# A change to a kernel

A Trainium2 kernel in Tile. Each change is traced through the code before it is run; then its result is given, and at the end why.

## The inputs

From the reference program:

~~~python
D_MODEL = 2048
BATCH = 1
SEQ = 256
DEPTH = 1
HEAD_DIM = 128
N_Q_HEADS = D_MODEL // HEAD_DIM
N_KV_HEADS = N_Q_HEADS // 4
Q_PER_KV = N_Q_HEADS // N_KV_HEADS
ATTN_WIDTH = N_Q_HEADS * HEAD_DIM
KV_WIDTH = N_KV_HEADS * HEAD_DIM
AXIS_ROPE_DIM = HEAD_DIM // 2
ROPE_THETA = 10000.0
Q_BLOCK = 128
FOURIER_GROUPS = 8
FOURIER_GROUP_DIM = 128
FOURIER_WIDTH = FOURIER_GROUPS * FOURIER_GROUP_DIM
N_BRANCHES = 2
IN_WIDTH = ATTN_WIDTH + 2 * KV_WIDTH + FOURIER_WIDTH + N_BRANCHES * D_MODEL
SPLIT_POINTS = [ATTN_WIDTH, ATTN_WIDTH + KV_WIDTH, ATTN_WIDTH + 2 * KV_WIDTH,
                ATTN_WIDTH + 2 * KV_WIDTH + FOURIER_WIDTH]
D_FF = ((8 * D_MODEL // 3 + 255) // 256) * 256
MACARON_WEIGHT = 0.5
GRID_W = 64
EPS = 1e-6
kernel_name = "hybrid_gated_fnet_axial_gqa_macaron"
_drawn_inputs = setup_inputs
def setup_inputs(seed: int = 0) -> dict:
    key = jax.random.key(seed)
    ks = jax.random.split(key, 21)
    def w(k, shape, fan_in):
        return jax.random.normal(k, shape, jnp.float32) * (fan_in ** -0.5)
    def gain(k, shape):
        return 1.0 + 0.05 * jax.random.normal(k, shape, jnp.float32)
    L = DEPTH
    return {
        "x": jax.random.normal(ks[0], (BATCH, SEQ, D_MODEL), jnp.float32),
        "ffn1_pre_g": gain(ks[1], (L, D_MODEL)),
        "ffn1_w_gate": w(ks[2], (L, D_MODEL, D_FF), D_MODEL),
        "ffn1_w_up": w(ks[3], (L, D_MODEL, D_FF), D_MODEL),
        "ffn1_w_down": w(ks[4], (L, D_FF, D_MODEL), D_FF),
        "ffn1_post_g": gain(ks[5], (L, D_MODEL)),
        "mix_pre_g": gain(ks[6], (L, D_MODEL)),
        "w_in": w(ks[7], (L, D_MODEL, IN_WIDTH), D_MODEL),
        "b_gate": 0.1 * jax.random.normal(ks[8], (L, N_BRANCHES, D_MODEL), jnp.float32),
        "q_norm_g": gain(ks[9], (L, HEAD_DIM)),
        "k_norm_g": gain(ks[10], (L, HEAD_DIM)),
        "w_attn_o": w(ks[11], (L, ATTN_WIDTH, D_MODEL), ATTN_WIDTH),
        "w_fourier": w(ks[12], (L, FOURIER_WIDTH, D_MODEL), FOURIER_WIDTH),
        "w_out": w(ks[13], (L, D_MODEL, D_MODEL), D_MODEL),
        "mix_post_g": gain(ks[14], (L, D_MODEL)),
        "ffn2_pre_g": gain(ks[15], (L, D_MODEL)),
        "ffn2_w_gate": w(ks[16], (L, D_MODEL, D_FF), D_MODEL),
        "ffn2_w_up": w(ks[17], (L, D_MODEL, D_FF), D_MODEL),
        "ffn2_w_down": w(ks[18], (L, D_FF, D_MODEL), D_FF),
        "ffn2_post_g": gain(ks[19], (L, D_MODEL)),
    }
def setup_inputs(seed=0):
    import zlib
    import numpy as np
    out = dict(_drawn_inputs(seed))
    spreads = {}
    factors = {'q_norm_g': 8.0, 'k_norm_g': 8.0, 'ffn2_post_g': 3.685}
    for name, (base, spread) in spreads.items():
        noise = np.random.default_rng([zlib.crc32(name.encode()), seed]).standard_normal(out[name].shape)
        drawn = base * np.exp(spread * noise) if base else spread * noise
        out[name] = __import__('jax').numpy.asarray(drawn.astype(out[name].dtype))
    for name, factor in factors.items():
        out[name] = (out[name] * factor).astype(out[name].dtype)
    return out
~~~

## The kernel

This version passes the check below. Parts that the changes do not touch are left out, as marked.

~~~python
import math
from contextlib import ExitStack
import numpy as np
import concourse.bass as bass
import concourse.tile as tile
from concourse import mybir
from concourse._compat import with_exitstack
F32 = mybir.dt.float32
F32R = mybir.dt.float32r
BF16 = mybir.dt.bfloat16
I32 = mybir.dt.int32
AF = mybir.ActivationFunctionType
ALU = mybir.AluOpType
AX = mybir.AxisListType
P = 128
D = 2048
S = 256
NT = S // P
KD = D // P
F = 5632
NB = 512
CK = 4
CW = CK * NB
HD = 128
NH = 16
NKV = 4
GROUPS = 8
GH = GROUPS // 2
HW = 64
OW = GH * (HW - 1)
PO = 2 * (HW - 1)
NS = 2 * GH
EW = OW + NS
NYR = 72
EPS = 1e-6
QSCALE = HD ** -0.5
WP = 2
# ... lines 38 to 50 stand in the diff
@with_exitstack
def encoder_layer(
    ctx: ExitStack,
    tc: tile.TileContext,
    x, xgT,
    f1_gate, f1_up, f1_gu, f1_down, f1_post,
    mix_pre, w_in, w_f, b_gate, q_g, k_g, w_ao, w_fo, w_fn, w_out, mix_post,
    f2_pre, f2_gate, f2_up, f2_gu, f2_down, f2_post,
    rope_cos, rope_sin, dft_pos, dft_ch, dft_ones, dft_mid, ident_in,
    out,
):
    nc = tc.nc
    pool = lambda name, bufs, **k: ctx.enter_context(tc.tile_pool(name=name, bufs=bufs, **k))
    const = pool("const", 1)
# ... lines 65 to 70 stand in the diff
    sm = pool("sm", 8)
    pmm = pool("pmm", 5, space=bass.MemoryType.PSUM)
    ptr = pool("ptr", 3, space=bass.MemoryType.PSUM)
# ... lines 74 to 81 stand in the diff
        return wk.tile(shape or [P, NB], F32R, tag="wk", name=name)
    def small(name, n):
        if n < 4:
            return sm.tile([P, n], F32, tag="sm" + str(n), name=name)
        return sm.tile([P, 5], F32, tag="sm5", name=name)[:, 0:n]
    latest = {}
    def split(hi, lo, src):
        a = A.activation(hi, src, AF.Copy)
        v = V.tensor_tensor(out=lo, in0=src, in1=hi.bitcast(F32), op=ALU.subtract)
        latest["A"], latest["V"] = a.ins, v.ins
    def mm3(ps, lh, ll, rh, rl, first, last, onto=False):
        T.matmul(ps, lh, rh, start=first, stop=False, skip_group_check=onto)
        T.matmul(ps, lh, rl, start=False, stop=False, skip_group_check=onto)
        return T.matmul(ps, ll, rh, start=False, stop=last, skip_group_check=onto)
    ident = const.tile([P, P], F32, name="ident")
    def piece(src, k0, n, pools=None):
        shape, part = [P, WP, NB], slice(0, n)
        raw = wraw.tile(shape, F32, tag="raw", name="raw")[:, part, :]
        load(raw, src.rearrange("p (k c) -> p k c", k=CK)[:, k0:k0 + n, :])
        pl, th, tl = pools or (wring, "hi", "lo")
        hi = pl.tile(shape, F32R, tag=th, name="whi")[:, part, :]
        lo = pl.tile(shape, F32R, tag=tl, name="wlo")[:, part, :]
        split(hi, lo, raw)
        return [(hi[:, k, :], lo[:, k, :]) for k in range(n)]
    def pieces(src, spare=None):
# ... lines 107 to 117 stand in the diff
            split(hi, lo, raw[:])
            return [(hi[:, j, :], lo[:, j, :]) for j in range(WP)]
        return [lambda k0=k0: part(k0) for k0 in range(0, CK, WP)]
    def weights(src, spare=None):
        return [t for load_part in pieces(src, spare) for t in load_part()]
    def rsqrt_steps(ssq, n, inv, name, mult=1.0, pre=None):
        up = (8.0 / 3.0 / mult) ** 2
        a, y, t, w, q, z, t2, w2, r = (small(name + c, n) for c in "aytwqzuvr")
        i = sm.tile([P, n], I32, tag="smi" + str(n), name=name + "i")
        if pre is None:
            yield r, V.tensor_scalar(out=a[:], in0=ssq, scalar1=inv * up, scalar2=EPS * up, op0=ALU.mult, op1=ALU.add)
        else:
            yield r, V.scalar_tensor_tensor(out=a[:], in0=ssq, scalar=inv * up, in1=pre, op0=ALU.mult, op1=ALU.add)
        yield r, V.tensor_scalar(out=i[:], in0=a[:].bitcast(I32), scalar1=1, scalar2=None, op0=ALU.logical_shift_right)
        yield r, V.tensor_scalar(out=y[:].bitcast(I32), in0=i[:], scalar1=-1.0, scalar2=float(0x5F3759DF),
                                 op0=ALU.mult, op1=ALU.add)
        yield r, V.tensor_tensor(out=t[:], in0=y[:], in1=y[:], op=ALU.mult)
        yield r, V.tensor_tensor(out=w[:], in0=t[:], in1=a[:], op=ALU.mult)
        yield r, V.scalar_tensor_tensor(out=q[:], in0=w[:], scalar=-10.0 / 3.0, in1=w[:], op0=ALU.add, op1=ALU.mult)
        yield r, V.scalar_tensor_tensor(out=z[:], in0=q[:], scalar=5.0, in1=y[:], op0=ALU.add, op1=ALU.mult)
        yield r, V.tensor_tensor(out=t2[:], in0=z[:], in1=z[:], op=ALU.mult)
        yield r, V.scalar_tensor_tensor(out=w2[:], in0=t2[:], scalar=-0.5 * 9.0 / 64.0, in1=a[:],
                                        op0=ALU.mult, op1=ALU.mult)
        yield r, V.scalar_tensor_tensor(out=r[:], in0=w2[:], scalar=1.5, in1=z[:], op0=ALU.add, op1=ALU.mult)
    def rsqrt(*args, **kw):
        for r, _ in rsqrt_steps(*args, **kw):
            pass
        return r
    def transpose4(src, hi_dst, lo_dst):
        pt = ptr.tile([P, 4, P], F32, tag="tr", name="pt")
        for j in range(4):
            T.transpose(pt[:, j, :], src[:, j * P:(j + 1) * P], ident[:])
        split(hi_dst, lo_dst, pt[:])
    def new_chunk(name):
# ... lines 152 to 158 stand in the diff
        step = KD / (len(between) + 1)
        done = 0
        for kg in range(KD // CK):
            wt = weights(w[nb, kg])
            for k in range(CK):
                kk = kg * CK + k
                while at and kk >= at[0][0]:
                    with tc.issue_after(mm.ins):
                        at.pop(0)[1]()
                if done < len(between) and kk >= (done + 1) * step:
                    if between[done]:
                        with tc.issue_after(mm.ins):
                            between[done]()
                    done += 1
                for t in range(NT):
                    mm = mm3(ps[t][:], u[t][0][:, kk, :], u[t][1][:, kk, :], *wt[k], kk == 0, kk == KD - 1)
        return ps
    def row_part(ch, wt, t, cb, y, first=False, part=slice(0, NB), onto=False):
        ps = pmm.tile([P, NB], F32, tag="mm", name="pr")[:, part]
        ts = slice(t * P, (t + 1) * P)
# ... lines 179 to 190 left out
    def row_block(ch, w, rb, y, first, between=(), inside={}):
# ... lines 192 to 201 left out
    def row_blocks(chs, w, rb, y, between=()):
# ... lines 203 to 206 left out
            ps = [pmm.tile([P, NB], F32, tag="mm", name="pr") for _ in range(NT)]
# ... lines 208 to 216 left out
    def last_rows(ch, w, rb, y, norm, nxt=None, w_next=None):
        ws = [weights(w[rb, cb], spare=SPARE[cb]) for cb in range(D // NB)]
# ... lines 219 to 234 left out
        wn = [part() for part in parts[0]]
# ... lines 236 to 247 left out
        ps = [pmm.tile([P, NB], F32, tag="mm", name="pc") for _ in range(NT)]
# ... lines 249 to 288 left out
            turn_behind(mm, 1, 1)
            give(1, 3)
            turn_behind(mm, 1, 2, 3)
# ... lines 292 to 301 stand in the diff
        def __init__(self, y, h, g_post, half, store=None):
            self.y, self.h, self.g, self.half, self.store = y, h, g_post, half, store
            ends = [0, 512, 1024, 1536, 1792, D] if store else range(0, D + 1, NB)
            self.parts = [(a, b - a) for a, b in zip(ends, ends[1:])]
            self.ssq = [small(f"ssq{t}", len(self.parts)) for t in range(NT)]
            self.pre, self.c = {}, {}
        def part(self, a, i):
            lo, n = self.parts[i]
            return a[:, lo:lo + n]
        def block(self, t, i, ps):
            y = self.part(self.y[t], i)
            junk = work("junk", [P, self.parts[i][1]])
            sq = A.activation(junk[:], ps, AF.Square, accum_out=self.ssq[t][:, i:i + 1])
            if self.store:
                A.activation(y, ps, AF.Copy)
                nc.gpsimd.tensor_tensor(out=y, in0=y, in1=self.part(self.g, i), op=ALU.mult)
                return
            m = V.tensor_tensor(out=y, in0=ps, in1=self.part(self.g, i), op=ALU.mult)
            tc.add_manual_dep(m.ins, sq.ins.name, mybir.DependencyInfo(mybir.DependencyClass.Sync, mybir.DependencyReason.DATA),
                              reason="one reader of a PSUM bank at a time")
        def sums(self, t):
            up = (8.0 / 3.0 / self.half) ** 2
            tot = small("tot", 1)
            V.tensor_reduce(out=tot[:], in_=self.ssq[t][:, 0:len(self.parts) - 1], axis=AX.X, op=ALU.add)
            self.pre[t] = small("pre", 1)
            V.tensor_scalar(out=self.pre[t][:], in0=tot[:], scalar1=up / D, scalar2=EPS * up, op0=ALU.mult, op1=ALU.add)
        def scale(self, t, beside=()):
            beside = iter(beside)
            last = self.ssq[t][:, len(self.parts) - 1:len(self.parts)]
            for self.c[t], _ in rsqrt_steps(last, 1, 1.0 / D, "c", self.half, pre=self.pre[t][:]):
# ... lines 332 to 334 left out
        def add(self, t, i):
# ... lines 336 to 340 left out
    class NextInput:
        def __init__(self, y, h, g_pre):
            self.y, self.h, self.g = y, h, g_pre
            self.u, self.rs, self.ssq = {}, {}, {}
# ... lines 345 to 365 left out
    class Forms:
        def __init__(self, u, rs):
            self.u, self.rs, self.seven, self.plain = u, rs, {}, {}
            self.rooms, self.used, self.size, self.full = [], 0, 0, 0
# ... lines 370 to 377 left out
                        rest = xpool.tile([P, 4, P], F32R, tag="xt", name="frest")
# ... lines 379 to 394 left out
        def chunk(self, kg):
            ks = slice(kg * CK, (kg + 1) * CK)
            a = chunk.tile([P, CK, S], F32, tag="ch_hi", name="un")
# ... lines 398 to 401 left out
            for q in range(CK // 2):
                pair = kg * CK // 2 + q
                if pair in BY_SEVEN:
                    f = chunk.tile([P, 7, P], F32, tag="ch_lo", name="sf")
                    k0, k1 = 2 * q, 2 * q + 1
                    a11, a12, a21, a22 = a[:, k0, 0:P], a[:, k1, 0:P], a[:, k0, P:S], a[:, k1, P:S]
# ... lines 408 to 414 left out
                else:
                    four = self.put(a[:, 2 * q:2 * q + 2, :].rearrange("p k (t c) -> p (k t) c", t=NT))
                    for i in range(2):
                        self.plain[2 * pair + i] = four[NT * i:NT * i + NT]
    turn = {"n": 0, "more": False}
    def ring(src):
# ... lines 421 to 427 stand in the diff
            lo = wring.tile([P, WP, NB], F32R, tag="lo", name="wlo")
        split(hi[:, 0:n, :], lo[:, 0:n, :], src)
        return [(hi[:, i, :], lo[:, i, :]) for i in range(n)]
    def raw_piece(src, i):
        raw = wraw.tile([P, WP, NB], F32, tag="raw", name="raw")
        load(raw[:], src.rearrange("p (i k c) -> p i k c", k=WP, c=NB)[:, i])
        return raw
    class Line:
        def __init__(self):
            self.queue, self.held = [], False
        def feed(self, ready, use, *then, hold=False):
            while len(self.queue) >= RING + RING_B8 * turn["more"]:
                self.next()
            self.queue.append([ready, use, then, hold])
            if not self.held:
                self.prepare()
# ... lines 444 to 448 left out
        def next(self):
# ... lines 450 to 453 left out
            for work_ in then:
                work_()
        def end(self):
            while self.queue:
                self.next()
# ... lines 459 to 479 stand in the diff
            while len(self.ready) <= SUMS_AHEAD and self.todo:
                self.fetch()
            return self.ready.pop(0)
    def swiglu(line, forms, w, sums_, hs, behind={}):
        ps, begun, x = {}, set(), {}
        def mul(n, a, b, last=False, onto=False):
            if n not in ps:
                ps[n] = ptr.tile([P, NB], F32, tag="tr", name="pc") if n in ("p5", "p7", "p1") else \
                    pmm.tile([P, NB], F32, tag="mm", name="pc")
            mm3(ps[n][:], *a, *b, n not in begun, last, onto)
            begun.add(n)
        def raw(pair, i):
            return raw_piece(w[pair // 2], pair % 2 * 2 + i)
        def plain(pair, i, *then, hold=False):
            def use(b):
                for t in range(NT):
# ... lines 496 to 502 stand in the diff
                x[out] = work(out)
            V.tensor_tensor(out=x[out][:], in0=ps[a][:], in1=x[b][:], op=op)
        def copy():
            x["x1"] = work("x1")
            A.activation(x["x1"][:], ps["p1"][:], AF.Copy)
        def silu(t):
            g = x["x" + "12"[t]]
            A.activation(g[:], g[:], AF.Silu)
        def times(t):
# ... lines 512 to 547 stand in the diff
                seven(b)
                if b in behind:
                    behind[b]()
    def row_line(line, ch, w, rb, y, way, ahead):
        first = way == "set"
# ... lines 553 to 556 left out
        def place(cb, t):
            pool, tag = rooms.get((cb, t), (pmm, "mm"))
            ps[cb, t] = pool.tile([P, NB], F32, tag=tag, name="pr")
# ... lines 560 to 589 left out
    def ffn(u, rs, wg, wu, wgu, wd, yname, tail, gate0, w_next=None, early=()):
        nblk = F // NB
        forms = Forms(u, rs)
# ... lines 593 to 616 left out
        line = Line()
        sums_ = Sums(wgu, nblk - PLAIN)
        end = []
# ... lines 620 to 636 left out
        norm, nxt = end
# ... lines 638 to 640 left out
    A.activation(warm[:], warm[:], AF.Silu)
    zero = wk.tile([P, NB], BF16, tag="wk", name="zero")
    V.memset(zero[:], 0.0)
    idle = [pmm.tile([P, NB], F32, tag="mm", name="idle") for _ in range(5)]
    for i in range(WARM):
# ... lines 646 to 651 stand in the diff
            wt = piece(f1_gate[0, kk // CK], kk % CK, n)
            xt = xpool.tile([P, 2, S + 1], F32, tag="xt", name="xt")[:, 0:n, :]
            load(xt, xgT[:, kk:kk + n, :])
            xv = xt[:, :, 0:S].rearrange("p k (t c) -> p k t c", t=NT)
# ... lines 656 to 665 left out
    def root_of_x(t):
        xt = big(f"x{t}")
        load(xt[:], x[t * P:(t + 1) * P, :])
        junk = big("junk8")
        ssq = small("ssx", 1)
        A.activation(junk[:], xt[:], AF.Square, accum_out=ssq[:])
        rs[t] = rsqrt(ssq[:], 1, 1.0 / D, f"r{t}")
    def tail(y):
        for t in range(NT):
# ... lines 675 to 709 stand in the diff
        ssq = small("ssq4", 4)
        heads = [slice(j * HD, (j + 1) * HD) for j in range(4)]
        for j, c in enumerate(heads):
            A.activation(q[:, c], ps[t][:, c], AF.Square, scale=rs[t][:, 0:1], accum_out=ssq[:, j:j + 1])
        r = rsqrt(ssq[:], 4, 1.0 / HD, "rh")
        V.tensor_scalar(out=r[:], in0=r[:], scalar1=rs[t][:, 0:1], scalar2=None, op0=ALU.mult)
# ... lines 716 to 719 left out
        V.tensor_tensor(out=o[:].rearrange("p (j c) -> p j c", j=4), in0=q3,
                        in1=gc[:, t, :].unsqueeze(1).to_broadcast([P, 4, HD]), op=ALU.mult)
        tmp = work("tmp")
        for half in range(2):
            vo = tmp[:].rearrange("p (j a h c) -> p j a h c", j=4, a=2, h=2)[:, :, :, half, :]
            vi = q[:].rearrange("p (j a h c) -> p j a h c", j=4, a=2, h=2)[:, :, :, 1 - half, :]
            vg = gs[:, t, :].rearrange("p (a h c) -> p a h c", a=2, h=2)[:, :, half, :]
# ... lines 727 to 734 stand in the diff
    def fold_tokens(b):
        a, e, o = work("ua"), work("ue"), work("uo")
        A.activation(a[:], cbs(nxt.y[0], b), AF.Copy, scale=rs[0][:, 0:1])
        for dst, op in ((e, ALU.add), (o, ALU.subtract)):
            V.scalar_tensor_tensor(out=dst[:], in0=cbs(nxt.y[1], b), scalar=rs[1][:, 0:1], in1=a[:], op0=ALU.mult, op1=op)
        bs = slice(4 * b, 4 * b + 4)
        for n, src in enumerate((e, o)):
            pt = ptr.tile([P, 4, P], F32, tag="tr", name="pt")
            for j in range(4):
                T.transpose(pt[:, j, :], src[:, j * P:(j + 1) * P], ident[:])
            split(ueo[n][0][:, bs, :], ueo[n][1][:, bs, :], pt[:])
            if n == 1:
# ... lines 747 to 772 stand in the diff
    pfold = {}
# ... lines 774 to 780 stand in the diff
        fraw[k] = raw
    def fold_f(k):
        if k == 0:
            pfold[0] = pmm.tile([P, NB], F32, tag="mm", name="pe")
# ... lines 785 to 787 left out
        raw = fraw.pop(k)
# ... lines 789 to 792 left out
        lo = wring.tile([P, 2, NB], F32R, tag="lo", name="wlo")
# ... lines 794 to 813 left out
    foT = []
    def fourier_positions(b):
# ... lines 816 to 827 left out
        po = ptr.tile([P, NB], F32, tag="tr", name="pa")
# ... lines 829 to 834 left out
        oh, ol = workr("oh", [P, 2 * WO]), workr("ol", [P, 2 * WO])
        split(oh[0:PO, :], ol[0:PO, :], po[0:PO, 0:2 * WO])
        return (ah, al), (oh, ol)
    pmid = {}
    def fourier_channels(b, i, a):
# ... lines 840 to 846 stand in the diff
        mm3(pb[:, 0:WO], dcs[0:PO, 0, P:2 * P], dcs[0:PO, 1, P:2 * P], oh[0:PO, c], ol[0:PO, c], True, True)
        c, m, o = slice(i * WE, (i + 1) * WE), slice(2 * WE, 3 * WE), pb[:, WO:WO + WE]
        mm3(o, dcs[0:PO, 0, 0:P], dcs[0:PO, 1, 0:P], ah[0:PO, c], al[0:PO, c], True, False)
        T.matmul(o, mid[:, i * P:(i + 1) * P], ah[0:NS, m], start=False, stop=False)
        T.matmul(o, mid[:, i * P:(i + 1) * P], al[0:NS, m], start=False, stop=True)
# ... lines 852 to 854 left out
        if i == 1:
            n = slice(2 * P + b * NYR, 2 * P + (b + 1) * NYR)
            T.matmul(o, mid[:, n], ah[0:NS, m], start=False, stop=False)
            T.matmul(o, mid[:, n], al[0:NS, m], start=False, stop=b == 1)
        split(foT[0][0][:, j, :], foT[0][1][:, j, :], pb[:, 0:2 * P])
        A.activation(dcol[:, j:j + 1], pb[:, 2 * P:2 * P + 1], AF.Copy)
        if j == 3:
            A.activation(mids[0:NYR, :], pmid[0][0:NYR, 0:P], AF.Copy)
            V.tensor_tensor(out=mids[64:NYR, :], in0=pmid[0][64:NYR, 0:P], in1=mids[64:NYR, :].bitcast(F32), op=ALU.subtract)
            A.activation(dcol[0:GROUPS, 4:5], pmid[0][0:GROUPS, P:P + 1], AF.Copy)
    mids = const.tile([NYR, P], F32R, name="mids")
    def fourier_parts():
        held = {}
        def positions(b):
            held[b] = fourier_positions(b)
        return [lambda: positions(0), lambda: fourier_channels(0, 0, held[0]), lambda: fourier_channels(0, 1, held[0]),
                lambda: positions(1), lambda: fourier_channels(1, 0, held[1]), lambda: fourier_channels(1, 1, held[1])]
    def turn_q(ch, q, t):
        ts = slice(t * P, (t + 1) * P)
        transpose4(q[t], ch[0][:, :, ts], ch[1][:, :, ts])
    def attn_scores(j, ch, t, ps):
        ts = slice(t * P, (t + 1) * P)
        nmx = small("nmx", 4)
        rsum = small("rsum", 4)
        for hh in range(2):
# ... lines 880 to 886 stand in the diff
            p = work("p", [P, 2, S])
            for i in range(2):
                hd = 2 * hh + i
                A.activation(p[:, i, :], sc[:, i, :], AF.Exp, bias=nmx[:, hd:hd + 1], scale=QSCALE,
                             accum_out=rsum[:, hd:hd + 1])
# ... lines 892 to 896 left out
    def attn_parts(j, ps, ch):
        held, po = [], {}
        def turn_p(hh, i):
# ... lines 900 to 903 left out
            ph, pl = workr("ph", [P, NT, S]), workr("pl", [P, NT, S])
            split(ph[:], pl[:], pt[:])
            return ph, pl
        def values(hh, i, ph, pl):
            if i == 0:
# ... lines 909 to 915 stand in the diff
            new = turn_p(*divmod(n, 2)) if n < 4 else None
            if n > 0:
                values(*divmod(n - 1, 2), *held.pop())
            held.append(new)
        return [lambda n=n: part(n) for n in range(5)]
    def gate(nb, dst, cb, between=(), at=()):
        ps = col_block(u, w_in, nb, between=between, at=at)
        bg = work("bg")
        load(bg[:], b_gate[:, (nb - 6) * NB:(nb - 5) * NB].partition_broadcast(P))
        for t in range(NT):
            z = work("z")
            V.scalar_tensor_tensor(out=z[:], in0=ps[t][:], scalar=rs[t][:, 0:1], in1=bg[:], op0=ALU.mult, op1=ALU.add)
            A.activation(cbs(dst[t], cb), z[:], AF.Sigmoid)
    ready = {}
    def fourier_weights(cb):
        acc = xpool.tile([P, NB], F32, tag="xt", name="acc")
        nraw, wn = xpool.tile([P, NB], F32, tag="xt", name="nraw"), workr("wn")
        load(nraw[0:NYR, :], w_fn[cb])
        A.activation(wn[0:NYR, :], nraw[0:NYR, :], AF.Copy)
        V.tensor_tensor(out=wn[32:40, :], in0=nraw[32:40, :], in1=wn[32:40, :].bitcast(F32), op=ALU.subtract)
        forms = []
        for j in range(4):
            raw = wraw.tile([P, 2, NB], F32, tag="raw", name="raw")
# ... lines 939 to 943 left out
            lo = wring.tile([P, 2, NB], F32R, tag="lo", name="wlo")
# ... lines 945 to 951 left out
        ready[cb] = acc, nraw, wn, forms
    def fourier_out(cb):
        acc, nraw, wn, forms = ready.pop(cb)
        pe, po = (pmm.tile([P, NB], F32, tag="mm", name="pf") for _ in range(2))
        for j, (hi, lo) in enumerate(forms):
            mm3(pe[:], foT[0][0][:, j, P:2 * P], foT[0][1][:, j, P:2 * P], hi[:, 0, :], lo[:, 0, :], j == 0, False)
            mm3(po[:], foT[0][0][:, j, 0:P], foT[0][1][:, j, 0:P], hi[:, 1, :], lo[:, 1, :], j == 0, False)
        g = slice(0, GROUPS)
        V.scalar_tensor_tensor(out=acc[g, :], in0=nraw[g, :], scalar=dcol[g, 4:5], in1=acc[g, :], op0=ALU.mult, op1=ALU.add)
        T.matmul(pe[:], mids[:], wn[0:NYR, :], start=False, stop=True)
        dh, dl = workr("dh"), workr("dl")
        split(dh[:], dl[:], acc[:])
        T.matmul(po[:], first[:], dh[:], start=False, stop=False)
        T.matmul(po[:], first[:], dl[:], start=False, stop=True)
        os_ = work("os")
        A.activation(os_[:], po[:], AF.Copy)
        for t, op in ((0, ALU.add), (1, ALU.subtract)):
# ... lines 969 to 979 stand in the diff
    kro = []
    gate(10, mB, 0, between=[lambda b=b: fold_tokens(b) for b in range(1, 4)]
         + [lambda t=t: kro.append(norm_rope(pk, "k", t)) for t in range(NT)])
    pq = col_block(u, w_in, 0, at=folds_at(4))
    qs = []
    gate(11, mB, 1, at=folds_at(4), between=[lambda t=t: qs.append(norm_rope(pq, "q", t)) for t in range(NT)])
    gate(12, mB, 2, at=folds_at(4), between=[lambda t=t: turn_k(t) for t in range(NT)])
    gate(13, mB, 3, at=folds_at(4))
    yA, zA = ([big(f"{n}{t}") for t in range(NT)] for n in ("yA", "zA"))
    mT = []
    def merged(cb):
        mT.append(new_chunk("mT"))
        for t in range(NT):
# ... lines 993 to 995 left out
            ts = slice(t * P, (t + 1) * P)
            transpose4(m, mT[cb][0][:, :, ts], mT[cb][1][:, :, ts])
    oT = {}
    for j in range(4):
# ... lines 1000 to 1017 left out
        if j in (1, 2):
            qs = []
            row_block(oT[j - 1], w_ao, j - 1, yA, j == 1,
                      between=[None] + [lambda t=t: qs.append(norm_rope(pq, "q", t)) for t in range(NT)])
    row_block(oT[2], w_ao, 2, yA, False, inside={divmod(n + 1, NT): part for n, part in enumerate(parts)})
    row_block(oT[3], w_ao, 3, yA, False, between=[None, None, lambda: merged(0), lambda: merged(1)])
# ... lines 1024 to 1031 stand in the diff
    for t in range(NT):
        load(h2[t][:], spill[t])
    pg = last_rows(prev, w_out, 3, y, norm, nxt, f2_gate[0])
    spill2 = [nc.dram_tensor(f"h2_spill{t}", [P, D], F32, kind="Internal").ap() for t in range(NT)]
    h3 = {}
    def finish():
        nxt.finish()
        for t in range(NT):
            load(spill2[t], h2[t][:])
    def store(t, lo, n):
        nc.sync.dma_start(out[t * P:(t + 1) * P, lo:lo + n], h3[t][:, lo:lo + n])
    def tail(y):
# ... lines 1044 to 1050 stand in the diff
    f32 = np.float32
    rows = S // 64
    row = np.repeat(np.arange(rows, dtype=f32), 64)
    col = np.tile(np.arange(64, dtype=f32), rows)
# ... lines 1055 to 1065 left out
    half = (p % 2).astype(np.float64)[:, None]
    pos = np.concatenate([cp, half, 0 * half, np.sin(ang)], 1) / math.sqrt(S * P)
    c = np.arange(HW)
    two = lambda a: np.block([[a, np.zeros_like(a)], [np.zeros_like(a), a]])
    cc, sc = np.cos(2 * np.pi * np.outer(c[1:], c) / P), np.sin(2 * np.pi * np.outer(c[1:], c) / P)
    ch = np.zeros((P, 2 * P))
    ch[0:PO, 0:P] = two(cc)
    ch[0:PO, P:] = two(sc)
    odd = np.zeros((P, P + 2))
    odd[:, 1:P:2] = 1.0
    first = np.zeros((P, P))
    first[:, 0] = 1.0
    sign = 1.0 - 2.0 * (c % 2)
    alt = np.zeros((P, GROUPS // 2, NYR))
    mid = np.zeros((NS, 2 * P + 2 * NYR))
    for g in range(GROUPS):
        for at in (0, 32, 64):
# ... lines 1083 to 1089 left out
        "rope_cos": by_tile(_mirror(cos)), "rope_sin": by_tile(_mirror(sin)),
# ... lines 1091 to 1106 left out
    mid = w[:, :, HW].reshape(GROUPS, D // NB, NB).transpose(1, 0, 2)
    for at in (0, 32, 64):
# ... lines 1109 to 1129 left out
    w_in = i["w_in"][0]
# ... lines 1131 to 1163 left out
~~~

## The check

Each version is built for the chip and then run in the instruction-level simulator with its race detector on. The run must end, and the outputs must be finite and agree with the reference within bounds. A version can fail by a data race, a semaphore race, a deadlock, NaN or inf, wrong values, a read of memory that it has not written, or a refusal by the build. The simulator fills memory that was never written with NaN and refuses most reads of bytes that still belong to an earlier tile. Tile gives a tile its slot at its first write; tiles of one tag take their slots in the order in which the code first writes them, while other ready work may be reordered; a deadlock over slots is found when the kernel is built.

## Change 1, to the kernel above

~~~diff
--- before.py
+++ after.py
@@ -38,13 +38,15 @@
 RAW_BUFS = 5
 RING = 6
 RING_B8 = 2
-SPARE = (None, None, "chunk", "u")
+SPARE = (None, None, "chunk", "rr")
 SPARE_NEXT = ("b8", None, None, None)
-B8 = 12
+B8 = 8
+RR = 2
+HALF = 6
 PLAIN = 2
 BY_SEVEN = (0, 1, 2, 3, 4, 5, 6)
 SUMS_AHEAD = 3
-CH = 3
+CH = 2
 WARM = 8
 F_AHEAD = 4
 ONTO = 2
@@ -65,6 +67,8 @@
     wraw = pool("wraw", RAW_BUFS)
     wring = pool("wring", RING)
     b8 = pool("b8", B8)
+    rr = pool("rr", RR)
+    half = pool("half", HALF)
     chunk = pool("chunk", CH)
     wk = pool("wk", 8)
     xpool = pool("xpool", 3)
@@ -74,8 +78,10 @@
     V, A, T = nc.vector, nc.scalar, nc.tensor
     def load(dst, src):
         nc.sync.dma_start(dst, src)
-    def big(name, dt=F32, shape=None):
-        return b8.tile(shape or [P, D], dt, tag="b8", name=name)
+    def big(name, dt=F32, shape=None, pl=b8):
+        return pl.tile(shape or [P, D], dt, tag="b8" if pl is b8 else "rr", name=name)
+    def small_room(name, dt, shape):
+        return half.tile(shape, dt, tag="half", name=name)
     def work(name, shape=None):
         return wk.tile(shape or [P, NB], F32, tag="wk", name=name)
     def workr(name, shape=None):
@@ -107,11 +113,12 @@
         whole = {}
         def part(k0):
             if spare in (None, "chunk"):
-                return piece(src, k0, WP, (chunk, "ch_hi", "ch_lo") if spare else None)
+                other = (chunk, "ch_hi", "ch_lo") if k0 == 0 else (half, "half", "half")
+                return piece(src, k0, WP, other if spare else None)
             if not whole:
                 for c in ("h", "l"):
                     shape = [P, CK, NB]
-                    whole[c] = big("w" + c, F32R, shape)
+                    whole[c] = big("w" + c, F32R, shape, rr if spare == "rr" else b8)
             raw = wraw.tile([P, WP, NB], F32, tag="raw", name="raw")
             load(raw[:], src.rearrange("p (k c) -> p k c", k=CK)[:, k0:k0 + WP, :])
             hi, lo = (whole[c][:, k0:k0 + WP, :] for c in "hl")
@@ -152,7 +159,7 @@
         return (chunk.tile([P, 4, S], F32R, tag="ch_hi", name=name + "h"),
                 chunk.tile([P, 4, S], F32R, tag="ch_lo", name=name + "l"))
     def new_u(t):
-        return tuple(big(f"u{c}{t}", F32R, [P, KD, P]) for c in "hl")
+        return tuple(big(f"u{c}{t}", F32R, [P, KD, P], rr if t else b8) for c in "hl")
     def col_block(u, w, nb, between=(), at=()):
         at = list(at)
         ps = [pmm.tile([P, NB], F32, tag="mm", name="pc") for _ in range(NT)]
@@ -292,10 +299,14 @@
         for kg in range(KD // CK):
             col(1, kg)
         return ps
-    def bcast(src, name):
-        g = big(name)
-        load(g[:], src.partition_broadcast(P))
-        return g
+    class Gains:
+        def __init__(self, src, name):
+            self.two = [small_room(name, F32, [P, D // 2]) for _ in range(2)]
+            for i, g in enumerate(self.two):
+                load(g[:], src[:, i * D // 2:(i + 1) * D // 2].partition_broadcast(P))
+        def __getitem__(self, at):
+            i, lo = divmod(at[1].start, D // 2)
+            return self.two[i][:, lo:lo + at[1].stop - at[1].start]
     def cbs(a, cb):
         return a[:, cb * NB:(cb + 1) * NB]
     class PostNorm:
@@ -421,7 +432,7 @@
         n = src.shape[1]
         i = turn["n"] = (turn["n"] + 1) % (RING + RING_B8)
         if turn["more"] and i % 4 == 1:
-            both = big("w2", F32R, [P, 2, WP, NB])
+            both = big("w2", F32R, [P, 2, WP, NB], rr)
             hi, lo = both[:, 0], both[:, 1]
         else:
             hi = wring.tile([P, WP, NB], F32R, tag="hi", name="whi")
@@ -459,21 +470,12 @@
     class Sums:
         def __init__(self, wgu, blocks):
             self.todo = [(wgu[f], pair) for f in range(blocks) for pair in BY_SEVEN]
-            self.ready, self.n = [], 0
-        def place(self):
-            n = self.n = self.n % 6 + 1
-            if n % 3 == 0:
-                return chunk.tile([P, WP, NB], F32, tag=("ch_hi", "ch_lo")[n // 6], name="ra")
-            if n % 3 == 1:
-                self.two = big("ra2", F32, [P, 2, WP, NB])
-            return self.two[:, n % 3 - 1]
+            self.ready = []
         def fetch(self):
-            if not self.todo:
-                return
             w, pair = self.todo.pop(0)
             src = w[pair // 2].rearrange("p (q i k c) -> p q i k c", q=2, i=2, c=NB)[:, pair % 2]
-            ra = self.place()
-            load(ra[:, :, :], src[:, 1])
+            ra = small_room("ra", F32, [P, WP, NB])
+            load(ra[:], src[:, 1])
             nc.gpsimd.dma_start(ra[:, 0, :], src[:, 0, 0], accum_op=ALU.add)
             self.ready.append(ra)
         def get(self):
@@ -496,7 +498,7 @@
                     for j in range(2):
                         k = 2 * pair + j
                         n = ("g0", "g1", "u0", "p5")[NT * i + t]
-                        mul(n, forms.plain[k][t], b[j], k == KD - 1, n == "p5")
+                        mul(n, forms.plain[k][t], b[j], k == KD - 1 and n != "g1", n == "p5")
             line.feed(lambda: ring(raw(pair, i)[:]), use, *then, hold=hold)
         def combine(out, a, b, op):
             if out not in x:
@@ -512,36 +514,42 @@
             g, up = x["x" + "12"[t]], x["x" + "43"[t]]
             V.tensor_tensor(out=up[:], in0=up[:], in1=g[:], op=ALU.mult)
             hs.append(up)
+        late = []
         def seven(pair, *then):
             a11, a12, na22, s1, s2, s3, s4 = forms.seven[pair]
             end = pair == BY_SEVEN[-1]
             h = {}
             def first():
-                h["b"], h["a"], h["s"] = raw(pair, 0), sums_.get(), work("s")
-                V.tensor_tensor(out=h["s"][:], in0=h["a"][:, 0, :], in1=h["a"][:, 1, :], op=ALU.subtract)
-                return ring(h["b"][:])
+                a = h["a"] = sums_.get()
+                b = ring(a[:])
+                V.tensor_tensor(out=a[:, 0, :], in0=a[:, 0, :], in1=a[:, 1, :], op=ALU.subtract)
+                return b
             def second():
-                V.tensor_tensor(out=h["b"][:], in0=h["s"][:].unsqueeze(1).to_broadcast([P, WP, NB]), in1=h["b"][:],
-                                op=ALU.subtract)
-                return ring(h["a"])
-            line.feed(first, lambda ws: (mul("p1", a11, ws[0], end), mul("g0", a12, ws[1])))
-            line.feed(second, lambda ws: (mul("p5", s1, ws[0], end), mul("u0", s4, ws[1])), *then[0:1], hold=end)
-            line.feed(lambda: ring(h["s"][:].unsqueeze(1)), lambda ws: mul("p6", s2, ws[0], end), *then[1:3], hold=end)
-            line.feed(lambda: ring(h["b"][:]), lambda ws: (mul("p7", s3, ws[0], end), mul("g1", na22, ws[1])), *then[3:],
-                      hold=end)
-        sums = [copy, lambda: combine("x2", "p6", "x1", ALU.add), lambda: combine("x4", "p5", "x2", ALU.subtract),
-                lambda: combine("x3", "p7", "x2", ALU.add)]
-        gates = [lambda: combine("x1", "g0", "x1", ALU.add), lambda: combine("x2", "g1", "x3", ALU.add),
+                b = h["b"] = raw(pair, 0)
+                r = ring(b[:])
+                V.tensor_tensor(out=b[:], in0=h["a"][:, 0:1, :].to_broadcast([P, WP, NB]), in1=b[:], op=ALU.subtract)
+                return r
+            line.feed(first, lambda ws: (mul("p5", s1, ws[0], end), mul("u0", s4, ws[1])))
+            while late:
+                late.pop()()
+            line.feed(second, lambda ws: (mul("p1", a11, ws[0], end), mul("g0", a12, ws[1])), *then[0:1], hold=end)
+            line.feed(lambda: ring(h["a"][:, 0:1, :]), lambda ws: mul("p6", s2, ws[0], end), *then[1:3], hold=end)
+            late.append(lambda: line.feed(lambda: ring(h["b"][:]),
+                                          lambda ws: (mul("p7", s3, ws[0], end), mul("g1", na22, ws[1], end)),
+                                          *then[3:], hold=end))
+        sums = [copy, lambda: combine("x2", "p6", "x1", ALU.add), lambda: combine("x4", "p5", "x2", ALU.subtract)]
+        gates = [lambda: combine("x3", "p7", "x2", ALU.add), lambda: combine("x2", "g1", "x3", ALU.add),
                  lambda: silu(0), lambda: silu(1)]
         ups = [lambda: combine("x4", "u0", "x4", ALU.add), lambda: times(0),
                lambda: combine("x3", "p5", "x3", ALU.subtract), lambda: times(1)]
         for kg in range(KD // CK):
             a, b = 2 * kg, 2 * kg + 1
             if kg == KD // CK - 1:
-                seven(a, *sums)
+                seven(a, *sums, *gates)
                 if a in behind:
                     behind[a]()
-                plain(b, 0, *gates, hold=True)
+                plain(b, 0, lambda: combine("x1", "g0", "x1", ALU.add), hold=True)
+                late.pop()()
                 plain(b, 1, *ups)
             else:
                 seven(a)
@@ -646,6 +654,48 @@
         T.matmul(idle[i % 5][:], zero[:, 0:P], zero[:], start=True, stop=True)
     u = [new_u(t) for t in range(NT)]
     h, rs = {}, {}
+    tabs = {}
+    def tables():
+        gq, gk = work("gq", [P, HD]), work("gk", [P, HD])
+        load(gq[:], q_g.partition_broadcast(P))
+        load(gk[:], k_g.partition_broadcast(P))
+        rc, rsn = work("rc", [P, NT, HD]), work("rsn", [P, NT, HD])
+        load(rc[:], rope_cos)
+        load(rsn[:], rope_sin)
+        for nm, g in (("q", gq), ("k", gk)):
+            gc = const.tile([P, NT, HD], F32, name="gc" + nm)
+            gs = const.tile([P, NT, HD], F32, name="gs" + nm)
+            for t in range(NT):
+                with tc.issue_after(latest["V"]):
+                    V.tensor_tensor(out=gc[:, t, :], in0=rc[:, t, :], in1=g[:], op=ALU.mult)
+                v = lambda a: a.rearrange("p (a h c) -> p a h c", a=2, h=2)
+                for half in range(2):
+                    with tc.issue_after(latest["V"]):
+                        V.tensor_tensor(out=v(gs[:, t, :])[:, :, half, :], in0=v(rsn[:, t, :])[:, :, half, :],
+                                        in1=v(g[:])[:, :, 1 - half, :], op=ALU.mult)
+            tabs[nm] = (gc, gs)
+    def constant(src, n):
+        raw = work("draw", [P, n])
+        load(raw[:], src)
+        return raw
+    WE, WO = P + 2, P
+    four = {}
+    def fourier_constants():
+        dps = four["dps"] = const.tile([P, 2, WE + WO], F32R, name="dps")
+        split(dps[:, 0, :], dps[:, 1, :], constant(dft_pos, WE + WO)[:])
+        dcs = four["dcs"] = const.tile([P, 2, 2 * P], F32R, name="dcs")
+        split(dcs[:, 0, :], dcs[:, 1, :], constant(dft_ch, 2 * P)[:])
+        odd = four["odd"] = const.tile([P, WE], F32R, name="odd")
+        A.activation(odd[:], constant(dft_ones[:, 0:WE], WE)[:], AF.Copy)
+        first = four["first"] = const.tile([P, P], F32R, name="first")
+        A.activation(first[:], constant(dft_ones[:, WE:WE + P], P)[:], AF.Copy)
+    def fourier_signs():
+        alt = four["alt"] = xpool.tile([P, GROUPS // 2, NYR], F32R, tag="xt", name="alt")
+        A.activation(alt[:].rearrange("p a b -> p (a b)"), constant(dft_ones[:, WE + P:], GROUPS // 2 * NYR)[:], AF.Copy)
+        mid = four["mid"] = xpool.tile([NS, 2 * P + 2 * NYR], F32R, tag="xt", name="mid")
+        mraw = work("mraw", [NS, 2 * P + 2 * NYR])
+        load(mraw[:], dft_mid)
+        A.activation(mid[:], mraw[:], AF.Copy)
     def gate0():
         ps = [pmm.tile([P, NB], F32, tag="mm", name="pc") for _ in range(NT)]
         for kk, n in [(0, 1), (1, 1)] + [(k, 2) for k in range(2, KD, 2)]:
@@ -675,35 +725,15 @@
             h[t] = big(f"h{t}")
             load(h[t][:], x[t * P:(t + 1) * P, :])
         def gains():
-            g_post, g_pre = bcast(f1_post, "gpost1"), bcast(mix_pre, "gpre1")
+            g_post, g_pre = Gains(f1_post, "gpost1"), Gains(mix_pre, "gpre1")
             return PostNorm(y, h, g_post, 0.5), NextInput(y, h, g_pre)
         return gains
     pk, nxt = ffn(u, rs, f1_gate, f1_up, f1_gu, f1_down, "y", tail, gate0, w_in[4],
-                  early=[lambda t=t: root_of_x(t) for t in range(NT)])
+                  early=[lambda t=t: root_of_x(t) for t in range(NT)] + [fourier_constants, fourier_signs, tables])
     u, rs = nxt.u, nxt.rs
     spill = [nc.dram_tensor(f"h_spill{t}", [P, D], F32, kind="Internal").ap() for t in range(NT)]
     for t in range(NT):
         load(spill[t], h[t][:])
-    gq, gk = work("gq", [P, HD]), work("gk", [P, HD])
-    load(gq[:], q_g.partition_broadcast(P))
-    load(gk[:], k_g.partition_broadcast(P))
-    rc, rsn = work("rc", [P, NT, HD]), work("rsn", [P, NT, HD])
-    load(rc[:], rope_cos)
-    load(rsn[:], rope_sin)
-    tabs = {}
-    def tables():
-        for nm, g in (("q", gq), ("k", gk)):
-            gc = const.tile([P, NT, HD], F32, name="gc" + nm)
-            gs = const.tile([P, NT, HD], F32, name="gs" + nm)
-            for t in range(NT):
-                with tc.issue_after(latest["V"]):
-                    V.tensor_tensor(out=gc[:, t, :], in0=rc[:, t, :], in1=g[:], op=ALU.mult)
-                v = lambda a: a.rearrange("p (a h c) -> p a h c", a=2, h=2)
-                for half in range(2):
-                    with tc.issue_after(latest["V"]):
-                        V.tensor_tensor(out=v(gs[:, t, :])[:, :, half, :], in0=v(rsn[:, t, :])[:, :, half, :],
-                                        in1=v(g[:])[:, :, 1 - half, :], op=ALU.mult)
-            tabs[nm] = (gc, gs)
     def norm_rope(ps, nm, t):
         gc, gs = tabs[nm]
         q = work("q")
@@ -727,8 +757,9 @@
             V.tensor_tensor(out=vo, in0=vi, in1=vg.unsqueeze(1).to_broadcast([P, 4, 2, 32]), op=ALU.mult)
         V.tensor_tensor(out=o[:], in0=o[:], in1=tmp[:], op=ALU.add)
         return o
-    kT = big("kT", F32R, [P, 2, 4, S])
-    vs = big("vs", F32R, [P, 2, NT, NB])
+    dps, dcs, odd, first, alt, mid = (four[n] for n in ("dps", "dcs", "odd", "first", "alt", "mid"))
+    kT = [small_room("kT" + c, F32R, [P, 4, S]) for c in "hl"]
+    vs = [small_room("vs" + c, F32R, [P, NT, NB]) for c in "hl"]
     ueo = [[big(f"u{n}{c}", F32R, [P, KD, P]) for c in "hl"] for n in "eo"]
     o0 = const.tile([P, KD], F32, name="o0")
     dcol = const.tile([P, GROUPS // 2 + 1], F32, name="dcol")
@@ -747,26 +778,7 @@
                 A.activation(o0[:, bs], pt[:, :, 0], AF.Copy, scale=-1.0 / math.sqrt(S * P))
     def turn_k(t):
         ts = slice(t * P, (t + 1) * P)
-        transpose4(kro[t], kT[:, 0, :, ts], kT[:, 1, :, ts])
-    def constant(src, n):
-        raw = work("draw", [P, n])
-        load(raw[:], src)
-        return raw
-    WE, WO = P + 2, P
-    dps = const.tile([P, 2, WE + WO], F32R, name="dps")
-    split(dps[:, 0, :], dps[:, 1, :], constant(dft_pos, WE + WO)[:])
-    dcs = const.tile([P, 2, 2 * P], F32R, name="dcs")
-    split(dcs[:, 0, :], dcs[:, 1, :], constant(dft_ch, 2 * P)[:])
-    odd = const.tile([P, WE], F32R, name="odd")
-    A.activation(odd[:], constant(dft_ones[:, 0:WE], WE)[:], AF.Copy)
-    first = const.tile([P, P], F32R, name="first")
-    A.activation(first[:], constant(dft_ones[:, WE:WE + P], P)[:], AF.Copy)
-    alt = xpool.tile([P, GROUPS // 2, NYR], F32R, tag="xt", name="alt")
-    A.activation(alt[:].rearrange("p a b -> p (a b)"), constant(dft_ones[:, WE + P:], GROUPS // 2 * NYR)[:], AF.Copy)
-    mid = xpool.tile([NS, 2 * P + 2 * NYR], F32R, tag="xt", name="mid")
-    mraw = work("mraw", [NS, 2 * P + 2 * NYR])
-    load(mraw[:], dft_mid)
-    A.activation(mid[:], mraw[:], AF.Copy)
+        transpose4(kro[t], kT[0][:, :, ts], kT[1][:, :, ts])
     fs, fraw = [], {}
     z2 = xpool.tile([P, 2, EW], F32, tag="xt", name="zs")
     zs = [z2[:, b, :] for b in range(2)]
@@ -774,7 +786,8 @@
     def add_on_the_way(dst, src):
         nc.gpsimd.dma_start(dst, src, accum_op=ALU.add)
     def load_f(k):
-        raw = chunk.tile([P, 2, NB], F32, tag=("ch_hi", "ch_lo")[k % 2], name="fraw")
+        raw = chunk.tile([P, 2, NB], F32, tag=("ch_hi", "ch_lo")[k % 2], name="fraw") if k % 6 < 4 else \
+            small_room("fraw", F32, [P, 2, NB])
         src = w_f[k].rearrange("p (b c) -> p b c", b=2)
         load(raw[:], src)
         add_on_the_way(raw[:, :, 0:OW], src[:, :, EW:NB])
@@ -840,7 +853,7 @@
         (ah, al), (oh, ol) = a
         j = 2 * b + i
         if j == 0:
-            foT.append(new_chunk("foT"))
+            foT.append([small_room("foT" + c, F32R, [P, 4, S]) for c in "hl"])
             pmid[0] = ptr.tile([P, NB], F32, tag="tr", name="pn")
         pb = ptr.tile([P, NB], F32, tag="tr", name="pb")
         c = slice(i * WO, (i + 1) * WO)
@@ -880,7 +893,7 @@
             sc = ptr.tile([P, 2, S], F32, tag="tr", name="sc")
             for i in range(2):
                 hd = 2 * hh + i
-                mm3(sc[:, i, :], ch[0][:, hd, ts], ch[1][:, hd, ts], kT[:, 0, j, :], kT[:, 1, j, :], True, True)
+                mm3(sc[:, i, :], ch[0][:, hd, ts], ch[1][:, hd, ts], kT[0][:, j, :], kT[1][:, j, :], True, True)
             mx = small("mx", 2)
             V.tensor_reduce(out=mx[:], in_=sc[:], axis=AX.X, op=ALU.max)
             V.tensor_scalar(out=nmx[:, 2 * hh:2 * hh + 2], in0=mx[:], scalar1=-QSCALE, scalar2=None, op0=ALU.mult)
@@ -909,7 +922,7 @@
                 po[hh] = ptr.tile([P, 2, S], F32, tag="tr", name="po")
             js = slice(j * HD, (j + 1) * HD)
             for kt in range(NT):
-                mm3(po[hh][:, i, :], vs[:, 0, kt, js], vs[:, 1, kt, js], ph[:, kt, :], pl[:, kt, :], kt == 0, kt == NT - 1)
+                mm3(po[hh][:, i, :], vs[0][:, kt, js], vs[1][:, kt, js], ph[:, kt, :], pl[:, kt, :], kt == 0, kt == NT - 1)
             if i == 1:
                 split(ch[0][:, 2 * hh:2 * hh + 2, :], ch[1][:, 2 * hh:2 * hh + 2, :], po[hh][:])
         def part(n):
@@ -969,11 +982,11 @@
             w = work("w")
             V.tensor_tensor(out=w[:], in0=pe[:], in1=os_[:], op=op)
             V.tensor_tensor(out=cbs(mB[t], cb), in0=w[:], in1=cbs(mB[t], cb), op=ALU.mult)
-    pv = col_block(u, w_in, 5, between=[nxt.finish, tables, lambda: fold_tokens(0)])
+    pv = col_block(u, w_in, 5, between=[nxt.finish, lambda: fold_tokens(0)])
     for t in range(NT):
         vt = work("vt")
         A.activation(vt[:], pv[t][:], AF.Copy, scale=rs[t][:, 0:1])
-        split(vs[:, 0, t, :], vs[:, 1, t, :], vt[:])
+        split(vs[0][:, t, :], vs[1][:, t, :], vt[:])
     mB = [big(f"mB{t}") for t in range(NT)]
     for k in range(F_AHEAD):
         load_f(k)
@@ -1024,8 +1037,8 @@
     y = [big(f"yo{t}") for t in range(NT)]
     row_blocks(mT[0:2], w_out, 0, y, between=[None, None, lambda: merged(2)])
     h2 = [big(f"h2{t}") for t in range(NT)]
-    g_post = bcast(mix_post, "gpost2")
-    g_pre = bcast(f2_pre, "gpre2")
+    g_post = Gains(mix_post, "gpost2")
+    g_pre = Gains(f2_pre, "gpre2")
     norm, nxt = PostNorm(y, h2, g_post, 1.0), NextInput(y, h2, g_pre)
     row_block(mT[2], w_out, 2, y, False, between=[None, None, lambda: merged(3)])
     prev = mT[3]
@@ -1044,7 +1057,7 @@
         for t in range(NT):
             h3[t] = big(f"h3{t}")
             load(h3[t][:], spill2[t])
-        return lambda: (PostNorm(y, h3, bcast(f2_post, "gpost3"), 0.5, store), None)
+        return lambda: (PostNorm(y, h3, Gains(f2_post, "gpost3"), 0.5, store), None)
     ffn(nxt.u, nxt.rs, f2_gate, f2_up, f2_gu, f2_down, "yf", tail, lambda: pg, early=[finish])
 _OUTS = [((S, D), "float32")]
 def _constants():
~~~

### Trace

1. Hunks in order.
- Constants: `B8` 12→8, `RR = 2`, `HALF = 6`, `CH` 3→2; `SPARE[3]` becomes "rr". Pools `rr` and `half` are added.
- `big` takes a pool; `small_room` gives tiles of tag "half".
- `pieces`: spare "chunk" puts k0 = 0 in `chunk` and k0 = 2 in `half`.
- `new_u`: t = 1 goes to `rr`.
- `bcast` becomes `Gains`, two half-width tiles.
- `ring`: `w2` goes to `rr`.
- `Sums`: every `ra` is in `half`.
- `swiglu`: `seven` is reordered through `late`; the stop on g1 moves.
- `tables`, `fourier_constants` and `fourier_signs` move into the `early` list of the first ffn; `alt` and `mid` stay in `xpool`, tag "xt".
- `kT`, `vs`, `foT` and some `fraw` move to `half`.

2. Space. Four fewer b8 plus two rr is −2 × 8192 B. One fewer chunk, two tags of 4096 B, is −8192 B. Six half slots are +24576 B. The net is 0, and each "half" tile is at most 4096 B (`[P, 4, S]`, `[P, WP, NB]`, `[P, D // 2]`).

3. Is the arithmetic of `seven` kept? `first` splits `a`, then writes `a[:, 0] = a0 - a1`, which Tile orders behind the split. `second` splits raw `b`, then writes `b = s - b`. p5/u0 get `a`, p1/g0 get `b`, p6 gets `s`, and p7/g1 get `s - b`, as before. The operands match.

4. Last pair, kg = 3, a = 6, b = 7. The queue is p5/u0, the late p7/g1 of pair 5, p1/g0 with copy, p6 with x2 and x4, plain(7,0) with x1 += g0, p7/g1 with `gates`, and plain(7,1) with `ups`. x4 = p5 − x2 reads x2 before g1 is added. x3 = p7 + x2 is formed first in `gates`, and silu(0) follows the g0 addition. g1 is no longer stopped in plain and is stopped by `mul("g1", na22, ws[1], end)`. Each accumulation still begins once, through `begun`. This closes.

5. Slots of "half". `get` leaves at most four `ra` live. At the end of the first ffn and of the mixer there are four Gains tiles plus two spare weight halves: six. In the mixer there are vs 2, kT 2 and fraw 2 (k = 4, 5, then 10, 11); foT 2 comes after fraw. The peak is six.

6. Slots of `rr` and b8. `w2` uses both rr slots in an ffn; spare "rr" and then u1 use them at its end. In b8: y 2, h 2, next weights 2 and u0 2 make 8. In the mixer, ueo 4, y 2 and u0 2 make 8, then mB takes y's room after `fold_tokens(3)`. yA, zA, mB and yo make 8. No surplus is seen.

7. Does CH = 2 block `merged(2)` inside `row_blocks(mT[0:2], ...)`? mT0 and mT1 may still be live. The split waits for their last matmuls, but those need only weights and pmm, not mT2. Two "tr" banks are held out of three. The write is delayed without a cycle. The permanent third chunk of the old mixer was foT, now in `half`.

8. `Gains.__getitem__`: the ranges 0, 512, 1024, 1536, 1792 never cross column 1024, so each is inside one tile. `a[:, lo:hi]` passes a pair of slices, and `at[1]` is the second. This closes for the printed callers.

9. New early uses of "xt". `fourier_signs` writes `alt` and `mid` from `xpool`, which has 3 slots. Their readers are the Fourier steps after the ffn has ended, so two of three slots stay held from there to the mixer. Who else takes "xt" in between? `rest = xpool.tile([P, 4, P], F32R, tag="xt", name="frest")` in `Forms`, live through the ffn's blocks.

10. How many frest tiles? `seven` unpacks 7 forms for each of 7 pairs, 49; plain pair 7 adds four, 53. Each is passed as `*a`, a hi and a lo, so 106 units of 512 B. One b8 tile holds 16 units. With y's two tiles held, 8 − 2 = 6 b8 rooms give 96 units. Ten remain, and a frest holds 4, so three are needed: all of `xpool`. The old count agrees: 12 less y 2, `ra2` 2 and `w2` 2 is also 6. The placing lines themselves are left out, so this count is derived from totals.

11. Which is written first, alt or frest? The ffn applies no rs in `silu` or `times`, so the forms carry it: `Forms(u, rs)`. `rs[t]` is set by `root_of_x`, an early item, as `nxt.finish` is for ffn2. Early items thus precede the forms, and `fourier_signs` stands in the same list. The lines placing the list are left out, so a later place for its last items cannot be excluded. If they are together, alt and mid take two slots and the first frest the third, then the second frest waits for one of the three to be released. The first frest is live through the ffn's blocks, which need the second; the release of alt or mid needs the Fourier matmuls, which need the ffn's output, which needs the frest: a cycle.

12. In the opposite order, would it hold? alt and mid would wait for ffn1's end with two `wk` inputs held out of eight. x1 to x4 and the hs tiles share the other six, so this would be slow but without a printed cycle.

13. `fourier_constants` and `tables` take `const` tiles and passing `wk` tiles. `latest["V"]` is an earlier instruction, so a cycle through it is unlikely. All names in `four` are filled before they are read, provided the early list is run whole.

14. Forecast: the arithmetic and the half, rr and b8 counts close exactly. The outstanding place is `alt`/`mid` against frest in the three "xt" slots, which by the counts of steps 10 and 11 gives a slot cycle at build. Hidden placement lines keep this short of certain.

Verdict before the run: it deadlocks (chance of passing: 42 in 100).

### Result

The version deadlocked.

~~~text
DeadlockException: Deadlock detected!
Tile ra_1305 (needed by I-1306, InstDMACopy from kernel.py::80) is waiting for a slot of tag 'half' of pool 'half' (bufs=6); all of that tag's slots are held by ra_1110, ra_1113, ra_1116, ra_1119, ra_1165, ra_1257.
Tile raw_1330 (needed by I-1331, InstDMACopy from kernel.py::80) is waiting for a slot of tag 'raw' (without tag= or offset=, a tile's tag is its name) of pool 'wraw' (bufs=5); all of that tag's slots are held by raw_1084, raw_1104, raw_1126, raw_1204, raw_1284.
Tile frest_1064 (needed by I-1065, InstActivation from kernel.py::95) is waiting for a slot of tag 'xt' of pool 'xpool' (bufs=3); all of that tag's slots are held by alt_521, frest_1059, mid_525.
Tile pr_1174 (needed by I-1181, InstMatmult from kernel.py::99) is waiting for a slot of tag 'mm' of pool 'pmm' (bufs=5); all of that tag's slots are held by pr_1070, pr_1071, pr_1133, pr_1134, pr_1173.
If the tiles on a line above must be live at the same time, raise bufs= for their tag or give some of them another tag.
  line 1173, in kernel: with tile.TileContext(nc) as tc:
~~~

## Trying a fix

Steps 9 to 11 found this fault. The message's `frest_1064` waits on tag 'xt' (bufs=3), held by `alt_521`, `mid_525` and `frest_1059`. The repair must place `fourier_signs` after the first ffn; its tiles are first needed by the Fourier steps.

~~~diff
--- before.py
+++ after.py
@@ -730,5 +730,5 @@
         return gains
     pk, nxt = ffn(u, rs, f1_gate, f1_up, f1_gu, f1_down, "y", tail, gate0, w_in[4],
-                  early=[lambda t=t: root_of_x(t) for t in range(NT)] + [fourier_constants, fourier_signs, tables])
+                  early=[lambda t=t: root_of_x(t) for t in range(NT)] + [fourier_constants, tables])
     u, rs = nxt.u, nxt.rs
     spill = [nc.dram_tensor(f"h_spill{t}", [P, D], F32, kind="Internal").ap() for t in range(NT)]
@@ -758,4 +758,5 @@
         V.tensor_tensor(out=o[:], in0=o[:], in1=tmp[:], op=ALU.add)
         return o
+    fourier_signs()
     dps, dcs, odd, first, alt, mid = (four[n] for n in ("dps", "dcs", "odd", "first", "alt", "mid"))
     kT = [small_room("kT" + c, F32R, [P, 4, S]) for c in "hl"]
~~~

The frest tiles get all three 'xt' slots during the ffn. Afterwards `alt`, `mid` and `z2` take the three in the order of the passing version. Space is unchanged, and only two short-lived `wk` inputs move. The waits on 'half', 'raw' and 'mm' look like consequences of the stalled frest. The main risk is a hidden slot cycle in the mixer, in `half` or in `chunk` with two buffers, which this early deadlock would have masked. Chance of passing: 73 in 100.

The patched version passed the check.

The pass confirms that moving the call of `fourier_signs` removes the slot cycle, and that the other three waits, for 'half', 'raw' and 'mm', needed no mend. It does not show how many `frest` tiles are live, and the patched version was not run on a chip. The patch cures the fault. It gives up only preparing `alt` and `mid` in the ffn. "Must place" in the try was too strict.

## Why change 1 failed

A tag's slots must cover the tiles that a phase needs live at once together with those held through it for a later reader. Tile releases a tile's slot only behind all of the tile's accesses, so `alt` and `mid`, once written, keep theirs until the Fourier steps have read them. In the passing kernel `alt` and `mid` were created after `ffn(...)` had returned, when no `frest` needed the tag.

On a chip. The build stops while the instructions are being ordered, so no program exists and nothing reaches a chip.

The trace in hindsight. Steps 9 to 11 decided it. Step 5 is false: "`get` leaves at most four `ra` live". Three stay ready after the pop, but earlier popped tiles can still await readers; the message lists six held. Step 14 repeats it in "close exactly". This did no harm: the patched version passed with `HALF = 6`. Steps 6, 7, 10, 11 and 12 rested in part on left-out lines. The result settles that `alt` and `mid` are written before the second `frest`, and that at least two `frest` are needed; the count of three is not shown.

To carry over. When a tile's first write moves ahead of a phase but its last reader stays behind it, count its pool tag's slots against that tile together with the most tiles of the same tag that the phase needs live at once.
